# A change to a kernel

A Trainium2 kernel in raw Bass for eight cores. Each change is traced through the code before it is run; then its result is given, and at the end why.

## The inputs

From the reference program:

~~~python
D_MODEL = 1024
BATCH = 1
SEQ = 512
DEPTH = 1
CHUNK = 64
D_MIX = D_MODEL
D_SSM = D_MIX // 2
SSM_GROUP = 16
N_SSM_GROUPS = D_SSM // SSM_GROUP
SSM_STATE = 64
D_CONV = D_MIX - D_SSM
CONV_WIDTH = 31
D_IN_PROJ = D_SSM + 2 * D_CONV
PEER_HEADS = 8
PEER_KEYS = 128
PEER_EXPERTS = PEER_KEYS * PEER_KEYS
PEER_TOPK = 16
PEER_DKEY = 256
PEER_HALF = PEER_DKEY // 2
PEER_BLOCK = 128
EPS = 1e-6
DT_MIN = 0.001
DT_MAX = 0.1
kernel_name = "hybrid_s5_conformer_peer_block"
~~~

The reference program's inputs, by name, type and shape, before any split over the cores:

~~~text
x: float32 [1, 512, 1024]
norm1_g: float32 [1, 1024]
w_in: float32 [1, 1024, 1536]
lam_re: float32 [1, 32, 64]
lam_im: float32 [1, 32, 64]
log_dt: float32 [1, 32]
ssm_b_re: float32 [1, 32, 64, 16]
ssm_b_im: float32 [1, 32, 64, 16]
ssm_c_re: float32 [1, 32, 16, 64]
ssm_c_im: float32 [1, 32, 16, 64]
ssm_d: float32 [1, 512]
glu_w: float32 [1, 32, 16, 16]
glu_b: float32 [1, 512]
conv_w: float32 [1, 31, 512]
conv_b: float32 [1, 512]
conv_ln_g: float32 [1, 512]
conv_ln_b: float32 [1, 512]
w_out: float32 [1, 1024, 1024]
norm2_g: float32 [1, 1024]
peer_wq: float32 [1, 1024, 2048]
peer_k1: float32 [1, 128, 128]
peer_k2: float32 [1, 128, 128]
peer_u: float32 [1, 16384, 1024]
peer_v: float32 [1, 16384, 1024]
final_g: float32 [1024]
~~~

## The kernel

This version passes the check below. Parts that the changes do not touch are left out, as marked.

~~~python
from contextlib import ExitStack
import numpy as np
import concourse.bass as bass
from concourse import mybir
F32 = mybir.dt.float32
F32R = mybir.dt.float32r
U32 = mybir.dt.uint32
ALU = mybir.AluOpType
ACT = mybir.ActivationFunctionType
AX_X = mybir.AxisListType.X
CORES = 8
P = 128
D = 1024
T = 512
OWN = T // CORES
NC = D // P
BANK = 512
GROUPS, CH, STATE = 32, 16, 64
PAIRS = GROUPS // 2
D_SSM = GROUPS * CH
SUB = P // CH
NSUB = T // SUB
OWN_SUB = OWN // SUB
PAST = NSUB - OWN_SUB
RUN = 8
RUNS = PAST // RUN
REV, FWD, NEAR, FAR = slice(0, SUB), slice(SUB, 2 * SUB), slice(2 * SUB, 2 * SUB + RUN), slice(
    2 * SUB + RUN, 2 * SUB + RUN + RUNS)
NK = 2 * SUB + RUN + RUNS
HALF_SUB = SUB // 2
D_CONV = D - D_SSM
CT = D_CONV // P
WIDTH = 31
XC = 96
C0 = XC - OWN - (WIDTH - 1)
HALO = XC - OWN
H_OWN, H_ALL = D_CONV // 2, D_CONV // 2 + D_CONV // 4
HEADS, KEYS, TOPK = 8, 128, 16
HP = HEADS // 2
EXPERTS = KEYS * KEYS
EPS = 1e-6
NEG = -3.0e38
U_SLOTS, V_SLOTS = 10, 11
BATCH = 4
V_LAG = 2 * BATCH + 1
ROUTE_AFTER = 1
BATCHES = HP * TOPK // BATCH
PER_HP = TOPK // BATCH
LHS_SLOTS = 4
HALF = PAIRS // 2
V_G1, V_G2, V_LG, V_LB, V_CB, V_GB = 0, 8, 16, 20, 24, 28
V_CW = 32
V_D = V_CW + CT * WIDTH
NV = V_D + CT
S_LR, S_LI, S_DT, S_BR, S_BI = (PAIRS * i for i in (0, 1, 2, 3, 3 + CH))
NS = S_BI + PAIRS * CH
PW = 2 * CH
QUADS = P // PW
TWO_PI = (6.28125, 0.0019350051879882812, 3.019916050e-07)
PER_TURN = 0.15915494309189535
MAGIC = 12582912.0
TURN = 6.283185
HOLDS = 4
REG_C = 21600
SUM_AT = 3
SUMS_AT = (3, 4, 5)
LAGS_FIRST = 2
TABLES_AFTER = {1: (4, 5), 2: (6, 7)}
LN_AFTER = 1
CONV_ORDER = (2, 0, 1, 3)
class Chain:
    def __init__(self, eng, sem):
        self.eng, self.sem, self.n = eng, sem, 0
    def step(self, ins):
        ins.then_inc(self.sem, 1)
        self.n += 1
        self.eng.wait_ge(self.sem, self.n)
def gather_order():
    n = HP * TOPK
    order = [("u", i) for i in range(V_LAG)]
    for i in range(V_LAG, n):
        order += [("u", i), ("v", i - V_LAG)]
    return order + [("v", i) for i in range(n - V_LAG, n)]
def build(nc, vecs, ssm, wdiag_d, cblk_d, bt_d, xw_d, xc_d, xr_d, winu_d, winc_d, wout_d, wq_d, bd_d, keys_d, g2_d, gf_d, u_tab, v_tab,
          out_d):
    with ExitStack() as ctx:
        def sb(name, shape, dt=F32):
            return ctx.enter_context(nc.sbuf_tensor(name, shape, dt))
        def sem(name):
            return ctx.enter_context(nc.semaphore(name))
        def sems(text):
            return map(sem, text.split())
        vec = sb("vec", [P, NV])
        ident = sb("ident", [P, P])
        mean_w = sb("mean_w", [P, P])
# ... lines 96 to 104 left out
        xn = sb("xn", [P, D])
        hc = sb("hc", [P, CT, XC])
        cv = sb("cv", [P, CT, OWN])
        cv_sq = sb("cv_sq", [P, CT, OWN])
        ln_std = sb("ln_std", [P, OWN])
# ... lines 110 to 123 left out
        yc = sb("yc", [P, CT, OWN])
        reg_a = sb("reg_a", [P, 4 * 4096])
        xw = reg_a[:, 0:4096].rearrange("p (k t) -> p k t", k=NC)
        winu = reg_a[:, 4096:8192].rearrange("p (k n) -> p k n", k=NC)
        winc = reg_a[:, 8192:16384].rearrange("p (h k n) -> p h k n", h=2, k=NC)
        xg = reg_a[:, 12288:16384].rearrange("p (k t) -> p k t", k=NC)
        u_sb = reg_a[:, 0:2048].rearrange("p (g j h) -> p g j h", g=GROUPS, j=4)
        u_sub = reg_a[:, 2048:4096].rearrange("p (g c) -> p g c", g=GROUPS)
        u_nat = reg_a[:, 4096:6144].rearrange("p (j n) -> p j n", j=4)
        sq_part = reg_a[:, 4096:4096 + T]
        z_prod = reg_a[:, 6144:6144 + 4 * HALF * PAST].rearrange("p (i a c) -> p i a c", i=4, a=HALF)
        reg_b = sb("reg_b", [P, 8192])
        sq = reg_b[:, 0:4096].rearrange("p (k t) -> p k t", k=NC)
# ... lines 137 to 152 left out
        topi = sb("topi", [P, 2, TOPK], U32)
        seli = sb("seli", [P, TOPK], U32)
        pos_u = sb("pos_u", [P, 2, TOPK], U32)
        TAB = PAIRS * NK
        reg_c = sb("reg_c", [P, REG_C])
        at = 0
        def cut(n):
            nonlocal at
            at += n
            return reg_c[:, at - n:at]
        m1_flat = cut(2 * PAIRS * P)
        m1 = m1_flat.rearrange("p (r a m) -> p r a m", r=2, a=PAIRS)
        ab_prod = m1_flat[:, PAIRS * P:].rearrange("p (a k h) -> p a k h", a=PAIRS, k=SUB)
        prm = cut(NS)
        c_flat = cut(2 * PAIRS * PW)
        c_in = c_flat.rearrange("p (r a m) -> p r a m", r=2, a=PAIRS)
        kd = c_flat.rearrange("p (n m) -> p n m", m=PW)
        masked = cut(2 * PAIRS * PW)
        kt = masked.rearrange("p (n e h) -> p n e h", e=2, h=CH)
        phase, half_sin = (masked[:, i * TAB:(i + 1) * TAB].rearrange("p (a k) -> p a k", a=PAIRS) for i in range(2))
        yT, y_sig, ys = (masked[:, i * CT * OWN:(i + 1) * CT * OWN].rearrange("p (a t) -> p a t", a=CT) for i in range(3))
        mag, cos, sin, pr, pi = (cut(TAB).rearrange("p (a k) -> p a k", a=PAIRS) for _ in range(5))
        neg_pi, decay, d_r, d_i, w_r, w_i, q_0, q_1 = (
            cut(PAIRS * SUB).rearrange("p (a k) -> p a k", a=PAIRS) for _ in range(8))
        small = cut(18 * PAIRS).rearrange("p (i a) -> p i a", i=18)
        ab_flat = cut(2 * PAIRS * P)
        ab_r, ab_i = (ab_flat[:, i * PAIRS * P:(i + 1) * PAIRS * P].rearrange("p (a j h) -> p a j h", a=PAIRS, j=SUB)
                      for i in range(2))
        own_s = [ab_flat[:, i * PAIRS * OWN:(i + 1) * PAIRS * OWN].rearrange("p (a t) -> p a t", a=PAIRS)
                 for i in range(4)]
        c_eff = cut(2 * PAIRS * PW).rearrange("p (r a m) -> p r a m", r=2, a=PAIRS)
        kernel_flat = cut(CT * SUB * P)
        kernels = kernel_flat.rearrange("p (n m) -> p n m", m=P)
        uT, u_skip = (cut(CT * OWN).rearrange("p (a t) -> p a t", a=CT) for _ in range(2))
        s_run, s_far = (cut(4 * HALF * RUNS).rearrange("p (i a q) -> p i a q", i=4, a=HALF) for _ in range(2))
        s_red = cut(4 * HALF).rearrange("p (i a) -> p i a", i=4)
        own_part = cut(2 * P).rearrange("p (i t) -> p i t", i=2)
        cprod = [reg_a[:, o:o + OWN * WIDTH].rearrange("p (t k) -> p t k", t=OWN) for o in (6144, 0, 2048, 4096)]
        wq = [reg[:, o:o + 4096].rearrange("p (k n) -> p k n", k=NC)
              for reg, o in ((reg_c, 0), (reg_a, 12288), (reg_a, 0), (reg_a, 8192))]
        uring = reg_c[:, 0:U_SLOTS * 1024].rearrange("p (s n) -> p s n", s=U_SLOTS)
        vring = reg_c[:, U_SLOTS * 1024:(U_SLOTS + V_SLOTS) * 1024].rearrange("p (s n) -> p s n", s=V_SLOTS)
        PS = ctx.enter_context(nc.psum_tensor("PS", [P, 8, BANK], F32))
        vec_in, prm_in, xc_in, misc_in, gb_in = sems("vec_in prm_in xc_in misc_in gb_in")
        chunk_in = [sem(f"chunk_in{k}") for k in range(NC)]
        w0_in = sem("w0_in")
        xg_done, ssum_done, xd_done, ftot_done = sems("xg_done ssum_done xd_done ftot_done")
        winc_in = [sem(f"winc_in{k}") for k in range(2)]
        wout_in = [sem(f"wout_in{k}") for k in range(2)]
        wq0_in = [sem(f"wq0_in{k}") for k in range(2)]
        wq_in = [sem(f"wq_in{k}") for k in range(HP)]
        const_ok, dve_chain, pool_chain = sems("const_ok dve_chain pool_chain")
        sq_done, sq_added, sq_out, own_sq_out, ms_done, std_done, rstd_done = sems(
            "sq_done sq_added sq_out own_sq_out ms_done std_done rstd_done")
        cb_in, warm_zero, kernels_zero = sems("cb_in warm_zero kernels_zero")
        dt_done, exps_done, mag_done, angle_done, trig_done = sems("dt_done exps_done mag_done angle_done trig_done")
        abr_done, abi_done, ceff_done, mask_done = sems("abr_done abi_done ceff_done mask_done")
        u_done, u_out, nat_out, uto_done, uto_out, skip_done = sems(
            "u_done u_out nat_out uto_done uto_out skip_done")
        m1_part, m1_out, ut_done, us_out_act, us_out_dve, z_done, z_read, s_ready, e_done = sems(
            "m1_part m1_out ut_done us_out_act us_out_dve z_done z_read s_ready e_done")
        kt_done, kt_out, kd_done, kernels_out = sems("kt_done kt_out kd_done kernels_out")
        y_done, y_out, gate_done, gsig_done, ys_done = sems("y_done y_out gate_done gsig_done ys_done")
        xcs_done, xcsq_done, v_done, g_done, gs_done, h_done, ht_done, hc_done = sems(
            "xcs_done xcsq_done v_done g_done gs_done h_done ht_done hc_done")
        cv_done, mean_done, cen_done, cvsq_done, var_done, lnstd_done, hn_done, yc_done = sems(
            "cv_done mean_done cen_done cvsq_done var_done lnstd_done hn_done yc_done")
        wo_done, x2_done, ss2_done, std2_done, rstd2_done, x2t_done, x2t_out, xn_done = sems(
            "wo_done x2_done ss2_done std2_done rstd2_done x2t_done x2t_out xn_done")
        q_done, q_out, qt_done, qt_out, s_done, s_used, top_done, eid_done, negmax_done, exp_done = sems(
            "q_done q_out qt_done qt_out s_done s_used top_done eid_done negmax_done exp_done")
        dots_done, gelu_done, lhs_done, v_used, u_used, peer_done, fin_done, fss_done, fstd_done, y_ready = sems(
            "dots_done gelu_done lhs_done v_used u_used peer_done fin_done fss_done fstd_done y_ready")
        out_stored = sem("out_stored")
        cprod_done, cprod_act, cprod_dve, fgain_done, frstd_done = sems(
            "cprod_done cprod_act cprod_dve fgain_done frstd_done")
        u_full = [sem(f"u_full{s}") for s in range(U_SLOTS)]
        v_full = [sem(f"v_full{s}") for s in range(V_SLOTS)]
        block = ctx.enter_context(nc.Block())
        order = gather_order()
        def taps_of(a):
            own = hc[:, a, C0:C0 + OWN]
            w = vec[:, V_CW + a * WIDTH:V_CW + (a + 1) * WIDTH].rearrange("p (o k) -> p o k", o=1)
            return (bass.AP(tensor=own.tensor, offset=own.offset, ap=[*own.ap, [1, WIDTH]]),
                    w.broadcast_to([P, OWN, WIDTH]))
        def outer(k, c0):
            n = k.shape[-1]
            return (k.rearrange("p a (k o) -> p a k o", o=1).broadcast_to([P, PAIRS, n, CH]),
                    prm[:, c0:c0 + PAIRS * CH].rearrange("p (a o h) -> p a o h", a=PAIRS, o=1).broadcast_to(
                        [P, PAIRS, n, CH]))
        @block.sync
        def _(sp):
            for k in range(NC):
                if k == 0:
                    sp.dma_start(vec[:], vecs).then_inc(vec_in, 16)
                sp.dma_start(xw[:, k, :], xw_d[:, k, :]).then_inc(chunk_in[k], 16)
                sp.dma_start(winu[:, k, :], winu_d[:, k, :]).then_inc(chunk_in[k] if k else w0_in, 16)
                if k == 0:
                    sp.dma_start(prm, ssm).then_inc(prm_in, 16)
            sp.dma_start(xc, xc_d).then_inc(xc_in, 16)
            sp.dma_start(c_in, cblk_d).then_inc(cb_in, 16)
            sp.dma_start(winc[:, 0], winc_d[:, 0]).then_inc(winc_in[0], 16)
            sp.dma_start(bd[:], bd_d).then_inc(misc_in, 16)
            sp.dma_start(keyT[:], keys_d).then_inc(misc_in, 16)
            for h in range(2):
                sp.dma_start(xr[h * OWN:(h + 1) * OWN, :], xr_d[h * OWN:(h + 1) * OWN, h * BANK:(h + 1) * BANK]
                             ).then_inc(misc_in, 16)
            sp.wait_ge(sq_added, 2)
            sp.dma_start(wout[:, 0:CT, :], wout_d[:, 0:CT, :]).then_inc(wout_in[0], 16)
            sp.wait_ge(u_done, 4)
            sp.dma_start(winc[:, 1], winc_d[:, 1]).then_inc(winc_in[1], 16)
            sp.wait_ge(z_done, 2)
            for i in range(2):
                half = slice(i * CT, (i + 1) * CT)
                sp.dma_start(wq[0][:, half], wq_d[0][:, half]).then_inc(wq0_in[i], 16)
            sp.wait_ge(g_done, 1)
            sp.dma_start(wq[3], wq_d[3]).then_inc(wq_in[3], 16)
            sp.wait_ge(ht_done, 1)
            sp.dma_start(wout[:, CT:NC, :], wout_d[:, CT:NC, :]).then_inc(wout_in[1], 16)
            sp.wait_ge(v_done, 1)
            sp.dma_start(wq[1], wq_d[1]).then_inc(wq_in[1], 16)
            sp.wait_ge(cv_done, CT)
            sp.dma_start(wq[2], wq_d[2]).then_inc(wq_in[2], 16)
            sp.wait_ge(wo_done, 1)
            sp.dma_start(g2b, g2_d).then_inc(gb_in, 16)
            for h in range(2):
                sp.dma_start(gfb[h * OWN:(h + 1) * OWN, :], gf_d[h * OWN:(h + 1) * OWN, h * BANK:(h + 1) * BANK]
                             ).then_inc(gb_in, 16)
            sp.wait_ge(y_ready, 1)
            sp.dma_start(out_d[:, 0:BANK], y_out_sb[0:OWN, :]).then_inc(out_stored, 16)
            sp.wait_ge(out_stored, 32)
        @block.gpsimd
        def _(pool):
            for table, each in ((kk, (1, 1)), (kf, (SUB, SUB * RUN))):
                for part, base, step in ((REV, SUB - 1, -1), (FWD, 1, 1), (NEAR, 0, each[0]), (FAR, 0, each[1])):
                    pool.iota(table[:, part], [[step, part.stop - part.start]], base=base, channel_multiplier=0,
                              allow_small_or_imprecise_dtypes=True).then_inc(pool_chain, 1)
            pool.iota(pid[:], [[0, 1]], base=0, channel_multiplier=1).then_inc(pool_chain, 1)
            pool.memset(ident[:], 0.0).then_inc(pool_chain, 1)
            pool.memset(dup_eye[:], 0.0).then_inc(pool_chain, 1)
            pool.memset(ones[:], 1.0).then_inc(const_ok, 1)
            pool.memset(epsc[:], EPS).then_inc(const_ok, 1)
            pool.memset(nth[:], 1.0 / 32).then_inc(const_ok, 1)
            pool.memset(mean_w[:], 1.0 / D_CONV).then_inc(const_ok, 1)
            pool.iota(iota16[:], [[1, TOPK]], base=0, channel_multiplier=0,
                      allow_small_or_imprecise_dtypes=True).then_inc(const_ok, 1)
            pool.wait_ge(pool_chain, 11)
            pool.affine_select(out=ident[:], in_=ident[:], compare_op=ALU.not_equal, fill=1.0, base=0,
                               pattern=[[-1, P]], channel_multiplier=1).then_inc(const_ok, 1)
            for n, base in enumerate((0, -OWN, OWN)):
                if n:
                    pool.wait_ge(pool_chain, 11 + n)
                pool.affine_select(out=dup_eye[:], in_=dup_eye[:], compare_op=ALU.not_equal, fill=1.0, base=base,
                                   pattern=[[-1, P]], channel_multiplier=1).then_inc(const_ok if n == 2 else pool_chain, 1)
            tt = pool.tensor_tensor
            pool.memset(kernel_flat, 0.0).then_inc(kernels_zero, 1)
            pool.wait_ge(hc_done, 2)
            pool.wait_ge(cprod_dve, 2)
            tt(cprod[3], *taps_of(3), ALU.mult).then_inc(cprod_done, 1)
            n_u = n_v = 0
            pool.wait_ge(y_done, 1)
            for kind, n in order:
                hp, k = divmod(n, TOPK)
                if kind == "u":
                    if k % 8 == 0:
                        pool.wait_ge(eid_done, n // 8 + 1)
                    s = n_u % U_SLOTS
                    if n_u >= U_SLOTS:
                        pool.wait_ge(u_used, n_u - U_SLOTS + 1)
                    pool.indirect_dma_start(uring[:, s, :], None, u_tab, bass.IndirectOffsetOnAxis(
                        ap=eid[:, hp, k:k + 1], axis=0)).then_inc(u_full[s], 16)
                    n_u += 1
                else:
                    s = n_v % V_SLOTS
                    if n_v >= V_SLOTS:
                        pool.wait_ge(v_used, n_v - V_SLOTS + 1)
                    pool.indirect_dma_start(vring[:, s, :], None, v_tab, bass.IndirectOffsetOnAxis(
                        ap=eid[:, hp, k:k + 1], axis=0)).then_inc(v_full[s], 16)
                    n_v += 1
        @block.scalar
        def _(act):
            act.wait_ge(warm_zero, 1)
            act.activation(warm[:], warm[:], ACT.Exp)
            act.wait_ge(vec_in, 16)
            def window_chunk(k):
                act.wait_ge(chunk_in[k], 32 if k else 16)
                act.activation(xg[:, k, :], xw[:, k, :], ACT.Copy, scale=vec[:, V_G1 + k:V_G1 + k + 1]
                               ).then_inc(xg_done, 1)
                act.activation(sq[:, k, :], xw[:, k, :], ACT.Square).then_inc(sq_done, 1)
            window_chunk(0)
            act.wait_ge(prm_in, 16)
            act.activation(small[:, 0, :], prm[:, S_DT:S_DT + PAIRS], ACT.Exp).then_inc(dt_done, 1)
            window_chunk(1)
            act.wait_ge(exps_done, 1)
            act.activation(mag, mag, ACT.Exp).then_inc(mag_done, 1)
# ... lines 348 to 368 left out
            def input_table(n):
                act.wait_ge(m1_part, n + 1)
                act.activation(m1[:, n // 4, (n % 4) * 4:(n % 4) * 4 + 4, :].rearrange("p a m -> p (a m)"),
                               PS[:, (5, 7)[n % 2], :], ACT.Copy).then_inc(m1_out, 1)
            def u_rows(j):
                act.wait_ge(u_done, j + 1)
                act.activation(u_sb[:, :, j, :], PS[:, j, :].rearrange("p (g h) -> p g h", g=GROUPS), ACT.Copy,
                               scale=rstd[:, j:j + 1]).then_inc(u_out, 1)
                act.activation(u_nat[:, j, :], PS[:, j, :], ACT.Copy, scale=rstd[:, j:j + 1]).then_inc(nat_out, 1)
# ... lines 378 to 390 left out
            for b in (0, 2):
                act.wait_ge(ut_done, b + 1)
                act.activation(u_sub[:, b * SUB:(b + 1) * SUB, :].rearrange("p g c -> p (g c)"), PS[:, b, :], ACT.Copy
                               ).then_inc(us_out_act, 1)
            act.wait_ge(kernels_zero, 1)
            act.wait_ge(kd_done, 1)
            for q in range(QUADS):
# ... lines 398 to 406 left out
            for a in range(CT):
                act.activation(u_skip[:, a], uT[:, a], ACT.Copy, scale=vec[:, V_D + a:V_D + a + 1]).then_inc(skip_done, 1)
            act.wait_ge(g_done, 1)
            for i, cols in enumerate((slice(0, H_OWN), slice(H_OWN, H_ALL))):
                act.activation(g_sig[:, cols], PS[:, 4, cols], ACT.Sigmoid, scale=rstd[:, T // P + i:T // P + i + 1]
                               ).then_inc(gs_done, 1)
            act.wait_ge(ht_done, 1)
            act.activation(hc[:].rearrange("p (e b) t -> p e b t", e=2)[:, :, :, HALO:XC],
                           PS[:, 7, 0:2 * P].rearrange("p (b e t) -> p e b t", b=2, e=2), ACT.Copy).then_inc(hc_done, 1)
            act.activation(hc[:, :, 0:HALO], PS[:, 7, 2 * P:3 * P].rearrange("p (a t) -> p a t", a=CT), ACT.Copy
                           ).then_inc(hc_done, 1)
            act.wait_ge(hc_done, 2)
            for k in range(WIDTH):
                ins = act.activation(cprod[1][:, :, k], hc[:, 1, C0 + k:C0 + k + OWN], ACT.Copy,
                                     scale=vec[:, V_CW + WIDTH + k:V_CW + WIDTH + k + 1])
            ins.then_inc(cprod_act, 1)
            act.wait_ge(y_done, 1)
            act.activation(yT.rearrange("p a t -> p (a t)"), PS[:, 6, 0:CT * OWN], ACT.Gelu).then_inc(y_out, 1)
            act.wait_ge(gate_done, CT)
            for a in range(CT):
                act.activation(y_sig[:, a, :], PS[:, 3, a * OWN:(a + 1) * OWN], ACT.Sigmoid,
                               bias=vec[:, V_GB + a:V_GB + a + 1]).then_inc(gsig_done, 1)
            act.activation(warm[:], epsc[:], ACT.Sqrt)
            act.wait_ge(cen_done, 1)
            act.activation(cv_sq[:], cv[:], ACT.Square).then_inc(cvsq_done, 1)
            act.wait_ge(var_done, 1)
            act.activation(ln_std[:], PS[:, 7, OWN:2 * OWN], ACT.Sqrt, bias=epsc[:]).then_inc(lnstd_done, 1)
            act.wait_ge(hn_done, 1)
            for a in range(CT):
                act.activation(yc[:, a], cv[:, a, :], ACT.Silu, bias=vec[:, V_LB + a:V_LB + a + 1],
                               scale=vec[:, V_LG + a:V_LG + a + 1]).then_inc(yc_done, 1)
            act.activation(warm[:], epsc[:], ACT.Sqrt)
            act.wait_ge(x2_done, 1)
# ... lines 440 to 443 left out
            def query(hp):
                act.wait_ge(q_done, hp + 1)
                act.activation(q_sb[:], PS[:, hp % 2, 0:2 * P], ACT.Copy, scale=ss2[:, 2:3]).then_inc(q_out, 1)
                act.wait_ge(qt_done, hp + 1)
                act.activation(qT[:].rearrange("p i n -> p (i n)"), PS[:, 2, 0:2 * P], ACT.Copy).then_inc(qt_out, 1)
            def exps(hp):
                act.wait_ge(negmax_done, hp + 1)
                act.activation(gates[:, hp, :], selv[:, hp, :], ACT.Exp, bias=gstat[:, hp, 0:1]).then_inc(exp_done, 1)
# ... lines 452 to 470 left out
        def _(pe):
            def square_sums(half):
                pe.wait_ge(const_ok, 7)
                for q in range(4):
                    k = half * 4 + q
                    pe.wait_ge(sq_done, k + 1)
                    mm = pe.matmul(PS[q * 32:(q + 1) * 32, 7, :], ones[:], sq[:, k, :], start=(half == 0),
                                   stop=(half == 1))
                mm.then_inc(sq_added, 1)
            def own_square_sums():
                pe.wait_ge(xcsq_done, 1)
                for k in range(NC):
                    q = k % 4
                    mm = pe.matmul(PS[q * 32:(q + 1) * 32, 6, 0:XC], ones[:], xc_sq[:, k, :], start=(k < 4),
                                   stop=(k >= 4))
                mm.then_inc(own_sq_out, 1)
            def mean_squares():
                pe.wait_ge(sq_out, 3)
                for j in range(T // P):
                    pe.matmul(PS[:, 4, j:j + 1], sq_part[:, j * P:(j + 1) * P], nth[:], start=True, stop=True)
                for i in range(2):
                    j = T // P + i
                    mm = pe.matmul(PS[:, 4, j:j + 1], own_part[:, i], nth[:], start=True, stop=True)
                mm.then_inc(ms_done, 1)
            def input_table(n):
                bank = PS[:, (5, 7)[n % 2], :]
                if n >= 2:
                    pe.wait_ge(m1_out, n - 1)
                else:
                    pe.wait_ge(sq_out, 1)
                pe.wait_ge((abr_done, abi_done)[n // 4], 1)
                for a in range(4):
                    src = (ab_r, ab_i)[n // 4][:, (n % 4) * 4 + a].rearrange("p j h -> p (j h)")
                    mm = pe.transpose(bank[:, a * P:(a + 1) * P], src, ident[:])
                mm.then_inc(m1_part, 1)
            def u_product(k, j):
                return pe.matmul(PS[:, j, :], xg[:, k, j * P:(j + 1) * P], winu[:, k, :], start=(k == 0),
                                 stop=(k == NC - 1))
# ... lines 509 to 532 left out
            def sub_inputs(b):
                pe.wait_ge(u_out, 4)
                pe.wait_ge(nat_out, b + 1)
                for g in range(b * SUB, (b + 1) * SUB):
                    for j2 in range(2):
                        rows = slice(j2 * 64, (j2 + 1) * 64)
                        mm = pe.matmul(PS[rows, b, (g % SUB) * NSUB:(g % SUB + 1) * NSUB],
                                       u_sb[rows, g].rearrange("p j h -> p (j h)"), ident[rows, rows], start=True,
                                       stop=True)
                mm.then_inc(ut_done, 1)
            def sub_states(half):
                pe.wait_ge(us_out_act, half + 1)
                pe.wait_ge(us_out_dve, half + 1)
                pe.wait_ge(m1_out, 8)
                for ri in range(2):
                    for g in range(half * GROUPS // 2, (half + 1) * GROUPS // 2):
                        a, rows = g // 2, slice((g % 2) * STATE, (g % 2 + 1) * STATE)
                        mm = pe.matmul(PS[rows, 2 * half + ri, (a % HALF) * NSUB:(a % HALF + 1) * NSUB],
                                       m1[:, ri, a, rows], u_sub[:, g, :], start=True, stop=True)
                mm.then_inc(z_done, 1)
            def y_part(a):
                return PS[a % 4 * PW:(a % 4 + 1) * PW, 6, (a // 4) * OWN:(a // 4 + 1) * OWN]
            def own_kernels():
                pe.wait_ge(ceff_done, 1)
                pe.wait_ge(m1_out, 7)
                for a in range(PAIRS):
                    for ri, ab in enumerate((ab_r, ab_i)):
                        mm = pe.matmul(PS[a % 4 * PW:(a % 4 + 1) * PW, 5, (a // 4) * P:(a // 4 + 1) * P],
                                       c_eff[:, ri, a, :], ab[:, a].rearrange("p j h -> p (j h)"), start=(ri == 0),
                                       stop=(ri == 1), skip_group_check=True)
                mm.then_inc(kt_done, 1)
            def own_inputs():
                for j in range(HALF_SUB):
                    for a in range(CT):
                        for j2 in range(2):
                            rows = slice(j2 * 64 + 32, j2 * 64 + 64)
                            mm = pe.transpose(PS[:, (4, 7)[j2], (j * CT + a) * 32:(j * CT + a + 1) * 32],
                                              u_nat[rows, j, a * P:(a + 1) * P], ident[rows, rows])
                mm.then_inc(uto_done, 1)
# ... lines 572 to 585 left out
                    for q in range(4):
                        mm = pe.matmul(bank[q * HALO:(q + 1) * HALO, H_OWN:H_ALL], xc[:, k, 0:HALO],
                                       winc[:, half, k, q * P:(q + 1) * P], **flags[k])
                mm.then_inc((g_done, v_done)[half], 1)
            def skip_term():
                pe.wait_ge(kernels_out, QUADS)
                pe.wait_ge(skip_done, CT)
                pe.matmul(PS[:, 6, 0:CT * OWN], ident[:], u_skip.rearrange("p a t -> p (a t)"), start=True, stop=False,
                          skip_group_check=True)
            def own_block(lags):
                for lag in lags:
                    for a in range(CT):
                        pe.matmul(PS[:, 6, a * OWN:(a + 1) * OWN].rearrange("p (c j) -> p c j", j=SUB)[:, :, lag:SUB],
                                  kernels[:, a * SUB + SUB - 1 - lag, :],
                                  uT[:, a, :].rearrange("p (c j) -> p c j", j=SUB)[:, :, 0:SUB - lag], start=False,
                                  stop=False, skip_group_check=True)
            def state_outputs(half):
                pe.wait_ge(e_done, half + 1)
                for a in range(half * HALF, (half + 1) * HALF):
                    for i in range(4):
                        mm = pe.matmul(y_part(a), c_eff[:, i // 2, a, :], own_s[i][:, a, :], start=False,
                                       stop=(half == 1 and i == 3), skip_group_check=True)
                return mm
            own_kernels()
            for b in range(4):
                sub_inputs(b)
            sub_states(0)
            sub_states(1)
            own_inputs()
            conv_product(0)
            conv_product(1)
            skip_term()
            own_block(range(LAGS_FIRST))
            pe.wait_ge(h_done, 2)
            for b in range(2):
                pe.transpose(PS[:, 7, b * P:(b + 1) * P], h_sb[:, b * P:(b + 1) * P], ident[:])
            pe.transpose(PS[:, 7, 2 * P:3 * P], h_sb[:, H_OWN:H_ALL], ident[:]).then_inc(ht_done, 1)
            own_block(range(LAGS_FIRST, SUB))
            state_outputs(0)
            state_outputs(1).then_inc(y_done, 1)
            def keep_clock(n):
                for _ in range(n):
                    pe.matmul(PS[:, 5, 0:2 * KEYS], ident[:], keyT[:].rearrange("p i n -> p (i n)"), start=True,
                              stop=True)
            pe.wait_ge(misc_in, 64)
            pe.wait_ge(y_out, 1)
            pe.wait_ge(z_read, 3)
            for a in range(CT):
                pe.matmul(PS[:, 3, a * OWN:(a + 1) * OWN], bd[:, a, :], yT[:, a, :], start=True, stop=True
                          ).then_inc(gate_done, 1)
            pe.wait_ge(h_done, 2)
            keep_clock(HOLDS)
            def project(lhs, w, start=False, stop=False):
                for h in range(2):
                    mm = pe.matmul(PS[h * OWN:(h + 1) * OWN, 4, :], lhs, w[:, h * BANK:(h + 1) * BANK], start=start,
                                   stop=stop)
                return mm
            def mean_of(x, col, tiles, done=None):
                for i, a in enumerate(tiles):
                    if done is None:
                        pe.wait_ge(cv_done, i + 1)
                    mm = pe.matmul(PS[:, 7, col:col + OWN], mean_w[:], x[:, a, :], start=(i == 0), stop=(i == CT - 1))
                mm.then_inc(done or mean_done, 1)
            mean_of(cv, 0, CONV_ORDER)
            pe.wait_ge(ys_done, 1)
            pe.wait_ge(wout_in[0], 16)
            for a in range(CT):
                project(ys[:, a], wout[:, a], start=(a == 0))
                if a == LN_AFTER:
                    pe.wait_ge(cvsq_done, 1)
                    mean_of(cv_sq, OWN, range(CT), var_done)
            pe.wait_ge(wout_in[1], 16)
            for a in range(CT):
                pe.wait_ge(yc_done, a + 1)
                mm = project(yc[:, a], wout[:, CT + a], stop=(a == CT - 1))
# ... lines 661 to 665 left out
            def queries(hp):
                if hp > 0:
                    pe.wait_ge(wq_in[hp], 16)
                if hp >= 2:
                    pe.wait_ge(q_out, hp - 1)
                for k in range(NC):
# ... lines 672 to 674 left out
                    for e in range(2):
                        mm = pe.matmul(PS[e * OWN:(e + 1) * OWN, hp % 2, 0:2 * P], x2T[:, k, :],
                                       wq[hp][:, k, e * 2 * P:(e + 1) * 2 * P], start=(k == 0), stop=(k == NC - 1))
                    if hp == 0 and k == SUM_AT:
                        pe.wait_ge(ss2_done, 1)
                        pe.matmul(PS[:, 5, 0:1], dup_eye[:], ss2[:, 0:1], start=True, stop=True).then_inc(ssum_done, 1)
                mm.then_inc(q_done, 1)
            def scores(hp):
                pe.wait_ge(q_out, hp + 1)
                for i in range(2):
                    mm = pe.transpose(PS[:, 2, i * P:(i + 1) * P], q_sb[:, i * P:(i + 1) * P], ident[:])
                mm.then_inc(qt_done, 1)
                pe.wait_ge(qt_out, hp + 1)
                if hp >= 2:
                    pe.wait_ge(s_used, hp - 1)
                for i in range(2):
                    mm = pe.matmul(PS[:, (3, 7)[hp % 2], i * P:(i + 1) * P], qT[:, i, :], keyT[:, i, :], start=True,
                                   stop=True)
                mm.then_inc(s_done, 1)
            def both_heads():
                pe.wait_ge(std2_done, 1)
                for h in range(2):
                    rows = slice(h * OWN, (h + 1) * OWN)
                    mm = pe.matmul(PS[:, 5 + h, :], dup_eye[rows, :], xr[rows, :], start=True, stop=True)
                mm.then_inc(xd_done, 1)
# ... lines 700 to 716 left out
        def _(dve):
            ch = Chain(dve, dve_chain)
            step = ch.step
            tt, ts, stt = dve.tensor_tensor, dve.tensor_scalar, dve.scalar_tensor_tensor
            dt, lrdt, lidt, den, fr, fi, t1, t2, nr, t3, t4, nfr, nfi, f1, f8, f64, tn = (
                small[:, i, :] for i in range(17))
            lr, li = prm[:, S_LR:S_LR + PAIRS], prm[:, S_LI:S_LI + PAIRS]
            def per_k(x, n):
                return x.rearrange("p (a k) -> p a k", k=1).broadcast_to([P, PAIRS, n])
            def each(k):
                return k.rearrange("p (o k) -> p o k", o=1).broadcast_to([P, PAIRS, k.shape[-1]])
            dve.memset(warm[:], 0.0).then_inc(warm_zero, 1)
            dve.wait_ge(prm_in, 16)
            dve.wait_ge(dt_done, 1)
# ... lines 731 to 733 left out
            tt(mag, per_k(lrdt, NK), each(kf[:]), ALU.mult).then_inc(exps_done, 1)
            step(ts(tn, lidt, PER_TURN, MAGIC, ALU.mult, ALU.add))
            step(ts(tn, tn, -MAGIC, None, ALU.add))
            step(stt(t1, tn, -TWO_PI[0], lidt, ALU.mult, ALU.add))
            step(stt(t2, tn, -TWO_PI[1], t1, ALU.mult, ALU.add))
            step(stt(t1, tn, -TWO_PI[2], t2, ALU.mult, ALU.add))
            step(ts(f1, t1, PER_TURN, None, ALU.mult))
            for small_f, large_f in ((f1, f8), (f8, f64)):
                step(ts(tn, small_f, float(SUB), MAGIC, ALU.mult, ALU.add))
                step(ts(tn, tn, -MAGIC, None, ALU.add))
                step(stt(large_f, small_f, float(SUB), tn, ALU.mult, ALU.subtract))
            own_k = slice(REV.start, FWD.stop)
            tt(phase[:, :, own_k], per_k(f1, 2 * SUB), each(kk[:, own_k]), ALU.mult)
            tt(phase[:, :, NEAR], per_k(f8, RUN), each(kk[:, NEAR]), ALU.mult)
            step(tt(phase[:, :, FAR], per_k(f64, RUNS), each(kk[:, FAR]), ALU.mult))
            step(ts(cos, phase, MAGIC, None, ALU.add))
            step(ts(cos, cos, -MAGIC, None, ALU.add))
            tt(phase, phase, cos, ALU.subtract).then_inc(angle_done, 1)
            dve.wait_ge(mag_done, 1)
            dve.wait_ge(trig_done, 2)
            step(tt(cos, half_sin, half_sin, ALU.mult))
            step(ts(cos, cos, -2.0, 1.0, ALU.mult, ALU.add))
            tt(pr, mag, cos, ALU.mult)
            step(tt(pi, mag, sin, ALU.mult))
# ... lines 758 to 766 left out
            a_r, a_i = (x[:, :, FWD.start] for x in (pr, pi))
            ts(nr, a_r, -1.0, None, ALU.add)
            tt(t1, lr, lr, ALU.mult)
            step(tt(t2, li, li, ALU.mult))
# ... lines 771 to 779 left out
            step(tt(fi, fi, den, ALU.mult))
            ts(nfr, fr, -1.0, None, ALU.mult)
            step(ts(nfi, fi, -1.0, None, ALU.mult))
            dve.wait_ge(xcsq_done, 1)
            dve.wait_ge(vec_in, 16)
            tt(xc, xc, vec[:, V_G1:V_G1 + NC].rearrange("p (k o) -> p k o", o=1).broadcast_to([P, NC, XC]), ALU.mult
               ).then_inc(xcs_done, 1)
            def per_m(x):
                return x.rearrange("p (a m) -> p a m", m=1).broadcast_to([P, PAIRS, PW])
            dve.wait_ge(cb_in, 16)
            tt(c_eff[:, 0], c_in[:, 0], per_m(fr), ALU.mult)
            step(tt(c_eff[:, 1], c_in[:, 1], per_m(fi), ALU.mult))
# ... lines 792 to 794 left out
            tt(c_eff[:, 1], c_eff[:, 1], c_in[:, 1], ALU.add).then_inc(ceff_done, 1)
            step(ts(pid[:], pid[:], 4, None, ALU.logical_shift_right))
            step(ts(pid[:], pid[:], 1, None, ALU.bitwise_and))
            step(dve.tensor_copy(mask[:, 1:2], pid[:]))
            ts(mask[:, 0:1], mask[:, 1:2], -1.0, 1.0, ALU.mult, ALU.add).then_inc(mask_done, 1)
            ts(neg_pi, pi[:, :, FWD], -1.0, None, ALU.mult)
            step(dve.tensor_copy(decay, mag[:, :, NEAR.start + 1:NEAR.start + 2].broadcast_to([P, PAIRS, SUB])))
            step(dve.memset(decay[:, :, 0:1], 0.0))
            dve.wait_ge(kt_out, 2)
            dve.transpose(kd.rearrange("p n m -> p (n m)"), masked).then_inc(kd_done, 1)
            for b in (1, 3):
                dve.wait_ge(ut_done, b + 1)
                dve.tensor_copy(u_sub[:, b * SUB:(b + 1) * SUB, :].rearrange("p g c -> p (g c)"), PS[:, b, :]
                                ).then_inc(us_out_dve, 1)
            def z_of(half, ri):
                return PS[:, 2 * half + ri, :].rearrange("p (a c) -> p a c", a=HALF)
# ... lines 811 to 833 left out
            def block_states():
                later = slice(1, SUB)
                c_n, s_n = (x[:, :, NEAR] for x in (cos, sin))
                banked = lambda x: x.rearrange("p (b a) k -> p b a k", b=2)[:, :, :, later]
# ... lines 838 to 841 left out
                tt(banked(d_i), z_i, banked(c_n), ALU.mult)
                tt(banked(q_1), z_r, banked(s_n), ALU.mult).then_inc(z_read, 1)
                dve.wait_ge(z_read, 3)
                tt(d_r[:, :, later], d_r[:, :, later], q_0[:, :, later], ALU.add)
                step(tt(d_i[:, :, later], d_i[:, :, later], q_1[:, :, later], ALU.subtract))
                flat = lambda x: x.rearrange("p a k -> p (a k)")
                dve.tensor_tensor_scan(flat(w_r), flat(decay), flat(d_r), 0.0, ALU.mult, ALU.add)
                step(dve.tensor_tensor_scan(flat(w_i), flat(decay), flat(d_i), 0.0, ALU.mult, ALU.add))
                tt(d_r, w_r, c_n, ALU.mult)
                tt(q_0, w_i, s_n, ALU.mult)
                tt(d_i, w_r, s_n, ALU.mult)
                step(tt(q_1, w_i, c_n, ALU.mult))
                tt(d_r, d_r, q_0, ALU.subtract)
                step(tt(d_i, d_i, q_1, ALU.add))
            def own_states(half):
                mine = slice(half * HALF, (half + 1) * HALF)
                dve.wait_ge(kt_done, 1)
                s_r, s_i = (x[:, mine].rearrange("p a (c o) -> p a c o", o=1).broadcast_to([P, HALF, OWN_SUB, SUB])
                            for x in (d_r, d_i))
                a_r, a_i, n_i = (x.rearrange("p a (o j) -> p a o j", o=1).broadcast_to([P, HALF, OWN_SUB, SUB])
                                 for x in (pr[:, mine, FWD], pi[:, mine, FWD], neg_pi[:, mine]))
                for i, (s, power) in enumerate(((s_r, a_r), (s_i, n_i), (s_r, a_i), (s_i, a_r))):
                    ins = tt(own_s[i][:, mine].rearrange("p a (c j) -> p a c j", j=SUB), s, power, ALU.mult)
                ins.then_inc(e_done, 1)
            past_state(0)
            past_state(1)
            block_states()
            dve.wait_ge(rstd_done, 1)
            dve.wait_ge(v_done, 1)
            for i, cols in enumerate((slice(0, H_OWN), slice(H_OWN, H_ALL))):
                dve.wait_ge(gs_done, i + 1)
                stt(h_sb[:, cols], PS[:, 5, cols], rstd[:, T // P + i:T // P + i + 1], g_sig[:, cols], ALU.mult,
                    ALU.mult).then_inc(h_done, 1)
            own_states(0)
            dve.wait_ge(hc_done, 2)
            tt(cprod[2], *taps_of(2), ALU.mult).then_inc(cprod_dve, 1)
            own_states(1)
            tt(cprod[0], *taps_of(0), ALU.mult).then_inc(cprod_dve, 1)
            def tap_sums(a):
                step(dve.tensor_reduce(cv[:, a, :], cprod[a], AX_X, ALU.add))
                ts(cv[:, a, :], cv[:, a, :], vec[:, V_CB + a:V_CB + a + 1], None, ALU.add).then_inc(cv_done, 1)
            dve.wait_ge(cprod_dve, 2)
            tap_sums(2)
            tap_sums(0)
            dve.wait_ge(cprod_act, 1)
            tap_sums(1)
            dve.wait_ge(cprod_done, 1)
            tap_sums(3)
            dve.wait_ge(gsig_done, CT)
            dve.wait_ge(y_out, 1)
            tt(ys, yT, y_sig, ALU.mult).then_inc(ys_done, 1)
            def per_a(x):
                return x.rearrange("p (o t) -> p o t", o=1).broadcast_to([P, CT, OWN])
            dve.wait_ge(mean_done, 1)
            tt(cv[:], cv[:], per_a(PS[:, 7, 0:OWN]), ALU.subtract).then_inc(cen_done, 1)
            dve.wait_ge(lnstd_done, 1)
            step(dve.reciprocal(ln_std[:], ln_std[:]))
            dve.wait_ge(cvsq_done, 1)
            dve.wait_ge(cen_done, 1)
            tt(cv[:], cv[:], per_a(ln_std[:]), ALU.mult).then_inc(hn_done, 1)
            dve.wait_ge(misc_in, 64)
            dve.wait_ge(wo_done, 1)
            tt(xr[:], PS[:, 4, :], xr[:], ALU.add).then_inc(x2_done, 1)
            dve.wait_ge(x2t_done, 1)
            for h in range(2):
                mine = slice(h * CT, (h + 1) * CT)
                tt(x2T[:, mine], PS[:, 6, :].rearrange("p (j h t) -> p h j t", j=CT, h=2)[:, h],
                   vec[:, V_G2 + h * CT:V_G2 + (h + 1) * CT].rearrange("p (j o) -> p j o", o=1).broadcast_to([P, CT, OWN]),
                   ALU.mult).then_inc(x2t_out, 1)
            dve.wait_ge(std2_done, 1)
            dve.reciprocal(ss2[:, 2:3], ss2[:, 1:2]).then_inc(rstd2_done, 1)
            n_top = 0
            def stage(ins):
                nonlocal n_top
                n_top += 1
                ins.then_inc(top_done, 1)
                dve.wait_ge(top_done, n_top)
            def top8(n, values, index, src, cut):
                part = slice(8 * n, 8 * n + 8)
                rows = range(len(src))
                for j in rows:
                    ins = dve.max(values[j][:, part], src[j])
                stage(ins)
                for j in rows:
                    ins = dve.max_index(index[j][:, part], values[j][:, part], src[j])
                    if n == 0:
                        ins = dve.match_replace(cut[j], values[j][:, part], src[j], NEG)
                stage(ins)
            def experts(hp, n):
                part = slice(8 * n, 8 * n + 8)
                ts(pos_u[:, 0, part], seli[:, part], 4, None, ALU.logical_shift_right)
                stage(ts(pos_u[:, 1, part], seli[:, part], TOPK - 1, None, ALU.bitwise_and))
                stage(dve.tensor_copy(pos_f[:, :, part], pos_u[:, :, part]))
                eq8 = eq[:, :, part]
# ... lines 936 to 943 left out
            def route(hp):
# ... lines 945 to 948 left out
                top8(0, *lists, src, rest)
                top8(1, *lists, rest, None)
                dve.sem_inc(s_used, 1)
                dve.tensor_copy(topf, topi[:])
# ... lines 953 to 956 left out
                experts(hp, 0)
                ts(gstat[:, hp, 0:1], selv[:, hp, 0:1], -1.0, None, ALU.mult)
                top8(1, [selv[:, hp]], [seli[:]], [cand_cut], None)
                dve.sem_inc(negmax_done, 1)
                experts(hp, 1)
            n_u = 0
            def dot(hp, k):
                nonlocal n_u
                s = n_u % U_SLOTS
                dve.wait_ge(u_full[s], 16 * (n_u // U_SLOTS + 1))
                ins = stt(uring[:, s, :], uring[:, s, :], 1.0, xn[:], ALU.mult, ALU.mult, accum_out=dots[:, hp, k:k + 1])
                ins.then_inc(u_used, 1)
                n_u += 1
            def normalise(hp):
                dve.wait_ge(exp_done, hp + 1)
                step(dve.tensor_reduce(gstat[:, hp, 1:2], gates[:, hp, :], AX_X, ALU.add))
                step(dve.reciprocal(gstat[:, hp, 2:3], gstat[:, hp, 1:2]))
            def weights(b):
                hp, i = divmod(b, PER_HP)
                part = slice(i * BATCH, (i + 1) * BATCH)
                dve.wait_ge(gelu_done, b + 1)
                step(stt(gates[:, hp, part], gates[:, hp, part], gstat[:, hp, 2:3], gact[:, hp, part], ALU.mult,
                         ALU.mult))
                if b >= LHS_SLOTS:
                    dve.wait_ge(v_used, (b - LHS_SLOTS + 1) * BATCH)
                tt(v_lhs[:, b % LHS_SLOTS], pair_eye[:].rearrange("p (o t) -> p o t", o=1).broadcast_to([P, BATCH, OWN]),
                   gates[:, hp, part].rearrange("p (k o) -> p k o", o=1).broadcast_to([P, BATCH, OWN]), ALU.mult
                   ).then_inc(lhs_done, 1)
# ... lines 985 to 1009 left out
            dve.wait_ge(fgain_done, 1)
            ts(y_out_sb, junk, ss2[:, 2:3], None, ALU.mult).then_inc(y_ready, 1)
def kernel(**inputs):
    import concourse.bacc as bacc
# ... lines 1014 to 1016 left out
    def channels(v):
        return v.reshape(-1, P).T
    def chunks(w):
        return w.reshape(-1, P, w.shape[-1]).transpose(1, 0, 2)
    def states(v):
        return v.reshape(PAIRS, 2, STATE, -1).transpose(1, 2, 0, 3).reshape(P, -1)
    def pair_blocks(v):
        out = np.zeros((2, STATE, PAIRS, 2, CH), np.float32)
        for e in range(2):
            out[e, :, :, e] = v.reshape(PAIRS, 2, CH, STATE)[:, e].transpose(2, 0, 1)
        return out.reshape(P, PAIRS, PW)
    def input_blocks(v):
        out = np.zeros((PAIRS, 2, CH, 2, STATE), np.float32)
        for e in range(2):
            out[:, e, :, e] = v.reshape(PAIRS, 2, STATE, CH)[:, e].transpose(0, 2, 1)
        return out.reshape(CT, P, P).transpose(1, 0, 2)
    taps = np.zeros((P, WIDTH, P), np.float32)
    taps[range(P), :, range(P)] = layer["conv_w"].T[:P]
    cw = layer["conv_w"].T.reshape(CT, P, WIDTH).transpose(1, 0, 2).reshape(P, -1)
    vecs = np.concatenate([channels(layer["norm1_g"]), channels(layer["norm2_g"]), channels(layer["conv_ln_g"]),
                           channels(layer["conv_ln_b"]), channels(layer["conv_b"]),
                           channels(layer["glu_b"]), cw, channels(layer["ssm_d"])], axis=1)
    log_dt = np.broadcast_to(layer["log_dt"][:, None], (GROUPS, STATE))
    ssm = np.concatenate([states(layer["lam_re"]), states(layer["lam_im"]), states(log_dt),
                          states(layer["ssm_b_re"]), states(layer["ssm_b_im"])], axis=1)
# ... lines 1042 to 1047 left out
    shared = {
        "vecs": vecs, "ssm": ssm,
        "wdiag": taps, "cblk": np.stack([pair_blocks(layer["ssm_c_re"]), pair_blocks(layer["ssm_c_im"])], axis=1),
        "bt": np.stack([input_blocks(layer["ssm_b_re"]), input_blocks(layer["ssm_b_im"])], axis=2),
        "winu": chunks(layer["w_in"][:, :D_SSM]),
        "winc": np.stack([chunks(layer["w_in"][:, D_SSM + D_CONV:]), chunks(layer["w_in"][:, D_SSM:D_SSM + D_CONV])],
                         axis=1),
        "wout": chunks(layer["w_out"]),
        "wq": layer["peer_wq"].reshape(NC, P, HP, 4 * P).transpose(2, 1, 0, 3), "bd": glu_bd, "keys": keys,
        "g2": np.broadcast_to(layer["norm2_g"], (P, D)), "gf": np.broadcast_to(a["final_g"], (P, D)),
        "u_tab": layer["peer_u"], "v_tab": layer["peer_v"],
# ... lines 1059 to 1072 left out
    args = {n.removesuffix("_in"): nc.dram_tensor(n, v.shape, F32, kind="ExternalInput").ap()
            for n, v in in_maps[0].items()}
    out = nc.dram_tensor("out", (OWN, D), F32, kind="ExternalOutput").ap()
    build(nc, args["vecs"], args["ssm"], args["wdiag"], args["cblk"], args["bt"], args["xw"], args["xc"], args["xr"],
          args["winu"], args["winc"], args["wout"], args["wq"], args["bd"], args["keys"], args["g2"], args["gf"], args["u_tab"], args["v_tab"], out)
    result = run_bass_kernel_spmd(nc, in_maps, core_ids=list(range(CORES)))
    return np.concatenate([r["out"] for r in result.results])[None]
~~~

## The check

Each version is built for the chip and then run in the instruction-level simulator with its race detector on. The run must end, and the outputs must be finite and agree with the reference within bounds. A version can fail by a data race, a semaphore race, a deadlock, NaN or inf, wrong values, a read of memory that it has not written, or a refusal by the build. The simulator fills memory that was never written with NaN and refuses most reads of bytes that still belong to an earlier tile.

## Change 1, to the kernel above

~~~diff
--- before.py
+++ after.py
@@ -187,6 +187,7 @@
         s_run, s_far = (cut(4 * HALF * RUNS).rearrange("p (i a q) -> p i a q", i=4, a=HALF) for _ in range(2))
         s_red = cut(4 * HALF).rearrange("p (i a) -> p i a", i=4)
         own_part = cut(2 * P).rearrange("p (i t) -> p i t", i=2)
+        wdiag = reg_a[:, 8192:8192 + WIDTH * P].rearrange("p (k m) -> p k m", k=WIDTH)
         cprod = [reg_a[:, o:o + OWN * WIDTH].rearrange("p (t k) -> p t k", t=OWN) for o in (6144, 0, 2048, 4096)]
         wq = [reg[:, o:o + 4096].rearrange("p (k n) -> p k n", k=NC)
               for reg, o in ((reg_c, 0), (reg_a, 12288), (reg_a, 0), (reg_a, 8192))]
@@ -204,7 +205,7 @@
         const_ok, dve_chain, pool_chain = sems("const_ok dve_chain pool_chain")
         sq_done, sq_added, sq_out, own_sq_out, ms_done, std_done, rstd_done = sems(
             "sq_done sq_added sq_out own_sq_out ms_done std_done rstd_done")
-        cb_in, warm_zero, kernels_zero = sems("cb_in warm_zero kernels_zero")
+        cb_in, warm_zero, kernels_zero, wdiag_in, dconv_done = sems("cb_in warm_zero kernels_zero wdiag_in dconv_done")
         dt_done, exps_done, mag_done, angle_done, trig_done = sems("dt_done exps_done mag_done angle_done trig_done")
         abr_done, abi_done, ceff_done, mask_done = sems("abr_done abi_done ceff_done mask_done")
         u_done, u_out, nat_out, uto_done, uto_out, skip_done = sems(
@@ -266,11 +267,13 @@
                 half = slice(i * CT, (i + 1) * CT)
                 sp.dma_start(wq[0][:, half], wq_d[0][:, half]).then_inc(wq0_in[i], 16)
             sp.wait_ge(g_done, 1)
-            sp.dma_start(wq[3], wq_d[3]).then_inc(wq_in[3], 16)
+            sp.dma_start(wdiag, wdiag_d).then_inc(wdiag_in, 16)
             sp.wait_ge(ht_done, 1)
             sp.dma_start(wout[:, CT:NC, :], wout_d[:, CT:NC, :]).then_inc(wout_in[1], 16)
             sp.wait_ge(v_done, 1)
             sp.dma_start(wq[1], wq_d[1]).then_inc(wq_in[1], 16)
+            sp.wait_ge(dconv_done, 1)
+            sp.dma_start(wq[3], wq_d[3]).then_inc(wq_in[3], 16)
             sp.wait_ge(cv_done, CT)
             sp.dma_start(wq[2], wq_d[2]).then_inc(wq_in[2], 16)
             sp.wait_ge(wo_done, 1)
@@ -307,7 +310,7 @@
             tt = pool.tensor_tensor
             pool.memset(kernel_flat, 0.0).then_inc(kernels_zero, 1)
             pool.wait_ge(hc_done, 2)
-            pool.wait_ge(cprod_dve, 2)
+            pool.wait_ge(cprod_dve, 1)
             tt(cprod[3], *taps_of(3), ALU.mult).then_inc(cprod_done, 1)
             n_u = n_v = 0
             pool.wait_ge(y_done, 1)
@@ -620,7 +623,14 @@
             for b in range(2):
                 pe.transpose(PS[:, 7, b * P:(b + 1) * P], h_sb[:, b * P:(b + 1) * P], ident[:])
             pe.transpose(PS[:, 7, 2 * P:3 * P], h_sb[:, H_OWN:H_ALL], ident[:]).then_inc(ht_done, 1)
-            own_block(range(LAGS_FIRST, SUB))
+            own_block(range(LAGS_FIRST, LAGS_FIRST + 1))
+            pe.wait_ge(wdiag_in, 16)
+            pe.wait_ge(hc_done, 2)
+            for k in range(WIDTH):
+                mm = pe.matmul(PS[:, 7, 0:OWN], wdiag[:, k, :], hc[:, 0, C0 + k:C0 + k + OWN], start=(k == 0),
+                               stop=(k == WIDTH - 1))
+            mm.then_inc(dconv_done, 1)
+            own_block(range(LAGS_FIRST + 1, SUB))
             state_outputs(0)
             state_outputs(1).then_inc(y_done, 1)
             def keep_clock(n):
@@ -876,13 +886,13 @@
             dve.wait_ge(hc_done, 2)
             tt(cprod[2], *taps_of(2), ALU.mult).then_inc(cprod_dve, 1)
             own_states(1)
-            tt(cprod[0], *taps_of(0), ALU.mult).then_inc(cprod_dve, 1)
             def tap_sums(a):
                 step(dve.tensor_reduce(cv[:, a, :], cprod[a], AX_X, ALU.add))
                 ts(cv[:, a, :], cv[:, a, :], vec[:, V_CB + a:V_CB + a + 1], None, ALU.add).then_inc(cv_done, 1)
-            dve.wait_ge(cprod_dve, 2)
+            dve.wait_ge(cprod_dve, 1)
             tap_sums(2)
-            tap_sums(0)
+            dve.wait_ge(dconv_done, 1)
+            ts(cv[:, 0, :], PS[:, 7, 0:OWN], vec[:, V_CB:V_CB + 1], None, ALU.add).then_inc(cv_done, 1)
             dve.wait_ge(cprod_act, 1)
             tap_sums(1)
             dve.wait_ge(cprod_done, 1)
~~~

### Trace

1. The hunks in order.
 - Hunk 1: a new view `wdiag` over `reg_a`, columns 8192 to 8192+31*128 = 12160, shaped [P, 31, 128].
 - Hunk 2: two new semaphores, `wdiag_in` and `dconv_done`.
 - Hunk 3: on the sync queue, `wdiag` is loaded after `g_done`, and the load of `wq[3]` moves behind `wait_ge(dconv_done, 1)`.
 - Hunk 4: the Pool wait on `cprod_dve` falls from 2 to 1.
 - Hunk 5: `own_block` is split, with 31 matmuls into `PS[:, 7, 0:OWN]` between its parts and `dconv_done` on the last.
 - Hunk 6: DVE drops the `cprod[0]` product. `tap_sums(0)` becomes a `ts` from `PS[:, 7, 0:OWN]` to `cv[:, 0, :]`, and the wait on `cprod_dve` becomes 1.

2. Which bytes lie under `wdiag`? Columns 8192 to 12160 fall inside `winc[:, 0]` (8192 to 12288) and `wq[3]` (8192 to 12288). `xg` starts at 12288. `z_prod` is 4*8*56 = 1792 columns, ending at 7936. `cprod` slots are 1984 long: 6144 to 8128, 0 to 1984, 2048 to 4032 and 4096 to 6080. None touches `wdiag`. The load follows `sp.wait_ge(g_done, 1)`, and `g_done` is raised by the last matmul of `conv_product(0)`. Per the Trainium skill's TensorE page, matmuls start and complete in program order, so the reads of `winc` half 0 are over by then. The middle of `conv_product` is left out, but the printed tail selects its weights by `half`.

3. Does `wq[3]` overwrite `wdiag` too early, or collide with its DMA? Its load waits for `dconv_done` 1, raised by matmul k=30. That matmul followed `pe.wait_ge(wdiag_in, 16)`, a full count of 16 on a semaphore with one DMA. Both the write and all 31 reads are ordered before the new load.

4. Operands and values. `wdiag_d` is `taps`, of shape [128, 31, 128], already an argument of `build`. `taps[p, k, p]` holds the tap k of channel p for the first 128 channels. The stationary operand is 128 by 128 and the moving operand is `hc[:, 0, 2+k:66+k]`: k=0 gives 2:66, k=15 gives 17:81, k=30 gives 32:96, and `XC` is 96. The result is the sum over k of tap times shifted input, for tile a=0. The bias is `vec[:, V_CB:V_CB+1]`, as `tap_sums(0)` would take. Output is 64 fp32 columns in one bank. DVE has one PSUM input and an SBUF pointer scalar, which is legal.

5. Bank 7 before the new group. The transposes of `h_sb` write columns 0 to 384, and ACT copies them to `hc` with two increments of `hc_done`. The new matmuls wait for `hc_done` 2, so ACT has finished reading bank 7. `start=True` at k=0 clears the bits of bank 7 only; the open accumulation in bank 6 is another bank and keeps its bits.

6. Can the waits form a cycle? PE at `wdiag_in` needs SP past `g_done`, which PE raised earlier. PE at `hc_done` needs ACT past `ht_done`, raised just before. SP at `ht_done` and `v_done` needs earlier PE work. SP at `dconv_done` needs PE, whose needs are already met; `wout_in[1]` and `wq_in[1]` are issued ahead of it. DVE at `dconv_done` needs only PE. `wq[3]` precedes `cv_done` 4, which DVE raises independently of it. No cycle appears.

7. The `cprod_dve` counts. The removed product was its second increment; both remaining waiters ask for 1, and `cprod[2]` raises 1. Does Pool now write `cprod[3]` (4096 to 6080) too early? Those columns held `u_nat`, read by the transposes of `own_inputs`. PE issues those before `ht_done`, and Pool waits for `hc_done` 2, which follows `ht_done`. That ordering is sufficient without the second count.

8. The count of `cv_done`. DVE raises it for tile 2, tile 0 (the new `ts`), tile 1 and tile 3: four, in `CONV_ORDER`. The SP wait for 4 can be met.

9. Who next writes `PS[:, 7, 0:OWN]` after the new group? It is `mean_of(cv, 0, CONV_ORDER)`, whose matmul is `pe.matmul(PS[:, 7, col:col + OWN], mean_w[:], x[:, a, :], start=(i == 0), ...)` with col=0: the same 64 columns of bank 7. Before it stands `pe.wait_ge(cv_done, i + 1)`.
 - i=0: tile 2, waits for `cv_done` 1, then writes with `start=True`.
 - i=1: tile 0, waits for 2.
 - i=3: tile 3, waits for 4.

10. Is the DVE read of those columns ordered before the i=0 write? DVE order is `tap_sums(2)` (raises `cv_done` to 1), `wait_ge(dconv_done, 1)`, then `ts(cv[:, 0, :], PS[:, 7, 0:OWN], ...)` (raises it to 2). The i=0 matmul is released by 1, which is raised before the `ts` even starts. In the kernel before the change, nothing on DVE read bank 7 at this point, so a count of 1 sufficed.

11. Could another wait on PE cover the gap? Between `dconv_done` and `mean_of`, PE waits on:
 - `e_done` 1 and 2, raised in `own_states`, which DVE issues before `tap_sums(2)`;
 - `misc_in`, a DMA;
 - `y_out`, raised by ACT after `y_done`, with no wait on the new `ts`;
 - `z_read` 3, raised in `block_states`, earlier on DVE;
 - `h_done` 2, also earlier on DVE.
None depends on the `ts`. ACT's path to `y_out` goes through `cprod[1]`, `y_done` and the Gelu, none of which waits for `cv_done`. So the read of bank 7 by DVE and the `start=True` write by PE are unordered.

12. What follows if they meet? The PSUM page of the Trainium skill says that a TensorE write and a VectorE read of one bank and quadrant must be kept apart by semaphore, as they collide otherwise. Here even the same words are involved, so a late read would take mean partial sums for convolution results. In a usual timing DVE may well finish first, since PE has about 20 lag matmuls, 64 state matmuls, the Gelu and the gate products ahead. That makes the values plausibly right, but is no ordering.

13. Weighing. Placement, values, counts and progress hold. One fault stands: the i=0 matmul of `mean_of` overwrites `PS[:, 7, 0:OWN]` on `cv_done` 1 while the new DVE read finishes only at 2. Wrong values would need an unlucky schedule, while the race detector needs only the missing order. The forecast is a reported data race in PSUM bank 7.

Verdict before the run: it fails with a data race (chance of passing: 10 in 100).

### Result

The version failed with a data race.

~~~text
PsumBankConflict: PSUM bank conflict (core 0): PE WRITE(PS) and the earlier DVE READ(PS) both use PSUM bank 7, partitions 0-31, and nothing orders them: the earlier instruction is DVE instruction #121 and engine PE is only synchronized with DVE instructions through #120.
Prior Instruction I-2006 : DVE TensorScalarPtr wait:S[dconv_done]>=1 out=[dt.float32@cv_set:[[256, 128], [1, 64]]] in=[dt.float32@PS_set+3584:[[4096, 128], [1, 64]], dt.float32@vec_set+24:[[160, 128], [1, 1]]] op0=AluOpType.add reverse0=False op1=AluOpType.bypass reverse1=False apply_transpose=False is_tensor_scalar_addr=False is_scalar_tensor_tensor=False is_tensor_tensor_scan=False negate_second_output=False  update:S[cv_done]++1
Current Instruction I-1452 :  PE Matmult wait:S[cv_done]>=1 out=[dt.float32@PS_set+3584:[[4096, 128], [1, 64]]] in=[dt.float32@cv_set+128:[[256, 128], [1, 64]], dt.float32@mean_w_set:[[128, 128], [1, 128]]] start_tensor_calc=True stop_tensor_calc=False tile_size=(128, 128) tile_position=(0, 0) 
~~~

## Trying a fix

Steps 9 to 11 found this fault. I-2006 is the new `ts`, DVE #121, reading `PS_set+3584`; I-1452 is the i=0 matmul of `mean_of`, synchronized only through #120 by `cv_done` 1. The first write must wait for count 2.

~~~diff
--- before.py
+++ after.py
@@ -654,5 +654,5 @@
                 for i, a in enumerate(tiles):
                     if done is None:
-                        pe.wait_ge(cv_done, i + 1)
+                        pe.wait_ge(cv_done, max(i + 1, 2))
                     mm = pe.matmul(PS[:, 7, col:col + OWN], mean_w[:], x[:, a, :], start=(i == 0), stop=(i == CT - 1))
                 mm.then_inc(done or mean_done, 1)
~~~

Count 2 of `cv_done` is raised by the new `ts`, so its read of bank 7 ends before the i=0 matmul writes. The second matmul keeps count 2, the last two keep 3 and 4. The `ts` needs only `dconv_done`, raised earlier by PE, so no cycle arises. No count or buffer changes. What remains is a second fault hidden by the first, perhaps in lines left out; the placements and values traced above make that unlikely. Chance of passing: 90 in 100.

The patched version passed the check.

The run confirms that count 2 of `cv_done` orders the pair for the detector; the patched version was not run on a chip. The patch cures the fault and keeps the whole change. "No count or buffer changes" is too wide: the count awaited at i=0 rises from 1 to 2. "The `ts` needs only `dconv_done`" leaves out `cprod_dve` 1, awaited earlier on DVE.

## Why change 1 failed

The deciding rule is in the PSUM page of the Trainium skill: engines that access one bank and quadrant must be kept apart by a semaphore. Before the change, `tap_sums(0)` read `cprod[0]` in SBUF, so the same `mean_of` lines had no DVE read of bank 7 to wait for. On a chip nothing would order the pair either; an overlap can raise `PSUM_COLLISION` and give the read wrong data, and a read that comes after the write takes a mean term for the convolution result.

The trace in hindsight. The forecast of a data race in bank 7 was right. Steps 9 to 11 decided it, and they hold. The recounts hold: `wdiag` ends at 12160, `z_prod` at 7936, windows 2:66 to 32:96, 20 lag matmuls and 64 state matmuls. Step 2 relied on the printed tail of `conv_product`, and step 11 on `block_states`, both partly left out. Step 12's "DVE may well finish first" is a guess on timing that no run shows. The patched version keeps the `wdiag` load, the `hc_done` wait and the lowered `cprod_dve` counts, so the doubts in steps 2, 6 and 7 are settled for the simulator only.

To carry over. When a change gives an engine a new access to a PSUM bank, find the accesses of other engines to the same bank and quadrants before and after it, and check that waits order each pair. Where a later access relies on a shared semaphore, as here, the count it waits for must reach the one that the new access raises, unless another wait already orders the two.
